# A change to a kernel

A Trainium2 kernel in Tile for eight cores. Each change is traced through the code before it is run; then its result is given, and at the end why.

## The inputs

From the reference program:

~~~python
D_MODEL = 1024
BATCH = 1
SEQ = 256
DEPTH = 2
PLE_DIM = 256
D_FF = 2752
M_HEADS = 4
M_HEAD_DIM = 256
M_WIDTH = M_HEADS * M_HEAD_DIM
M_CHUNK = 64
CONV_K = 4
A_Q_HEADS = 16
A_KV_HEADS = 4
A_HEAD_DIM = 64
A_GROUP = A_Q_HEADS // A_KV_HEADS
A_WIDTH = A_Q_HEADS * A_HEAD_DIM
A_KV_WIDTH = A_KV_HEADS * A_HEAD_DIM
WINDOW = 128
A_BLOCK = 128
EPS = 1e-6
N_IN = 4 * M_WIDTH + 2 * M_HEADS + A_WIDTH + 2 * A_KV_WIDTH + 2 * D_MODEL
kernel_name = "hybrid_mlstm_swa_macaron_ple"
_drawn_inputs = setup_float32
def setup_float32(seed: int = 0) -> dict:
    key = jax.random.key(0)
    ks = jax.random.split(key, 32)
    def w(k, fan_in, fan_out, scale=1.0):
        return jax.random.normal(k, (DEPTH, fan_in, fan_out), jnp.float32) * (scale * fan_in ** -0.5)
    def gain(k, n):
        return 1.0 + 0.05 * jax.random.normal(k, (DEPTH, n), jnp.float32)
    f_bias = jnp.linspace(3.0, 6.0, M_HEADS, dtype=jnp.float32)[None, :] + 0.1 * jax.random.normal(ks[10], (DEPTH, M_HEADS), jnp.float32)
    return {
        "x": jax.random.normal(ks[0], (BATCH, SEQ, D_MODEL), jnp.float32),
        "p": jax.random.normal(ks[1], (DEPTH, BATCH, SEQ, PLE_DIM), jnp.float32),
        "ffn1_norm": gain(ks[2], D_MODEL),
        "ffn1_w_gate": w(ks[3], D_MODEL, D_FF),
        "ffn1_w_up": w(ks[4], D_MODEL, D_FF),
        "ffn1_w_down": w(ks[5], D_FF, D_MODEL, 0.5),
        "mix_norm": gain(ks[6], D_MODEL),
        "w_in": w(ks[7], D_MODEL, N_IN),
        "m_conv_w": jax.random.normal(ks[8], (DEPTH, CONV_K, 2 * M_WIDTH), jnp.float32) * (CONV_K ** -0.5),
        "m_conv_b": 0.02 * jax.random.normal(ks[9], (DEPTH, 2 * M_WIDTH), jnp.float32),
        "m_igate_b": 0.1 * jax.random.normal(ks[11], (DEPTH, M_HEADS), jnp.float32),
        "m_fgate_b": f_bias,
        "m_out_norm": gain(ks[12], M_WIDTH),
        "a_q_norm": gain(ks[13], A_HEAD_DIM),
        "a_k_norm": gain(ks[14], A_HEAD_DIM),
        "a_sinks": 0.5 * jax.random.normal(ks[15], (DEPTH, A_Q_HEADS), jnp.float32),
        "w_branch_m": w(ks[16], M_WIDTH, D_MODEL),
        "w_branch_a": w(ks[17], A_WIDTH, D_MODEL),
        "w_out": w(ks[18], D_MODEL, D_MODEL, 0.5),
        "ffn2_norm": gain(ks[19], D_MODEL),
        "ffn2_w_gate": w(ks[20], D_MODEL, D_FF),
        "ffn2_w_up": w(ks[21], D_MODEL, D_FF),
        "ffn2_w_down": w(ks[22], D_FF, D_MODEL, 0.5),
        "ple_norm": gain(ks[23], D_MODEL),
        "ple_gate_w": w(ks[24], D_MODEL, D_MODEL),
        "ple_proj_w": w(ks[25], PLE_DIM, D_MODEL, 0.5),
    }
def setup_float32(seed=0):
    import zlib
    import numpy as np
    out = dict(_drawn_inputs(seed))
    spreads = {}
    factors = {'ffn1_norm': 3.786,
     'mix_norm': 3.174,
     'm_conv_b': 46.192,
     'm_igate_b': 200.0,
     'm_out_norm': 5.676,
     'a_q_norm': 8.0,
     'a_k_norm': 8.0,
     'a_sinks': 56.852,
     'ffn2_norm': 4.157,
     'ple_norm': 37.663}
    for name, (base, spread) in spreads.items():
        noise = np.random.default_rng([zlib.crc32(name.encode()), seed]).standard_normal(out[name].shape)
        drawn = base * np.exp(spread * noise) if base else spread * noise
        out[name] = __import__('jax').numpy.asarray(drawn.astype(out[name].dtype))
    for name, factor in factors.items():
        out[name] = (out[name] * factor).astype(out[name].dtype)
    return out
def setup_inputs():
    return {k: jnp.asarray(v).astype(jnp.bfloat16) for k, v in setup_float32(0).items()}
~~~

## The kernel

This version passes the check below.

~~~python
import math
import concourse.bass as bass
from concourse import mybir
BF = mybir.dt.bfloat16
HF = mybir.dt.float16
F32 = mybir.dt.float32
AF = mybir.ActivationFunctionType
ALU = mybir.AluOpType
AX = mybir.AxisListType
GROUP = [list(range(8))]
ALL = ("core_a", "core_b", "hbm")
PAIR = ("core_a", "core_b")
P = 128
T = 256
KC = 8
EPS = 1e-6
HALF = (slice(0, 128), slice(128, 256))
def input_shard_spec():
    return {
        "ffn1_w_gate": (None, None, ALL),
        "ffn1_w_up": (None, None, ALL),
        "ffn1_w_down": (None, ALL, None),
        "mix_norm": (None, ALL),
        "m_igate_b": (None, PAIR),
        "m_fgate_b": (None, PAIR),
        "m_out_norm": (None, ALL),
        "a_sinks": (None, ALL),
        "w_branch_m": (None, None, ALL),
        "w_branch_a": (None, None, ALL),
        "w_out": (None, None, ALL),
        "ffn2_norm": (None, ALL),
        "ffn2_w_gate": (None, None, ALL),
        "ffn2_w_up": (None, None, ALL),
        "ffn2_w_down": (None, ALL, None),
        "ple_norm": (None, ALL),
        "ple_gate_w": (None, None, ALL),
        "ple_proj_w": (None, None, ALL),
    }
def kernel(tc, ins, outs):
    nc = tc.nc
    pid = nc.sync.partition_id()
    head = nc.sync.snap(pid // 2)
    with (
        tc.sbuf_pool(name="const", bufs=1) as cp,
        tc.sbuf_pool(name="wts", bufs=1) as wp,
        tc.sbuf_pool(name="exch", bufs=1) as xp,
        tc.sbuf_pool(name="work", bufs=2) as kp,
        tc.psum_pool(name="ps", bufs=1) as pp,
    ):
        Kernel(tc, nc, ins, outs, pid, head, cp, wp, xp, kp, pp).run()
class Kernel:
    def __init__(self, tc, nc, ins, outs, pid, head, cp, wp, xp, kp, pp):
        self.tc, self.nc, self.ins, self.outs = tc, nc, ins, outs
        self.pid, self.head = pid, head
        self.cp, self.wp, self.xp, self.kp, self.pp = cp, wp, xp, kp, pp
    def const(self, name, shape, dt):
        return self.cp.tile(shape, dt, name=name, tag=name)
    def work(self, name, shape, dt, bufs=2):
        if name in ("it", "ft", "ab", "lf", "nm"):
            return self.kp.tile(shape, dt, name=name, tag="rowf", bufs=3)
        if name in ("am", "d2", "hm", "ma", "mm", "tp", "pls", "gz"):
            return self.kp.tile(shape, dt, name=name, tag="f32", bufs=4)
        if name in ("hb", "ho"):
            return self.kp.tile(shape, dt, name=name, tag={"hb": "hg", "ho": "sq"}[name], bufs=2)
        if name in ("aqk", "ar", "tg", "asq", "qn", "act", "hmb", "ha", "mg", "e2"):
            bufs = 1
        return self.kp.tile(shape, dt, name=name, tag=name, bufs=bufs)
    def psA(self, name, dt=F32, shape=None):
        return self.pp.tile(shape or [P, 512], dt, name=name, tag="A", bufs=4)
    def psB(self, name, dt=F32, shape=None):
        return self.pp.tile(shape or [P, 512], dt, name=name, tag="B", bufs=3)
    def psS(self, name, dt=F32, shape=None):
        return self.pp.tile(shape or [P, 512], dt, name=name, tag="S", bufs=1)
    def run(self):
        nc, tc = self.nc, self.tc
        self.h = self.const("hres", [P, T], F32)
        self.last = None
        mine = nc.tensor.partition_id()
        self.mate = nc.tensor.snap(nc.s_assert_within(mine // 2 * 4 + 1 - mine, 0, 7, skip_runtime_bounds_check_because="the index with its lowest bit flipped stays below 8"))
        self.load_x()
        self.plan()
        self.need("f1", 0)
        self.need("f1d", 0)
        self.early_params()
        for n in ("qk", "aqk", "if"):
            self.need("mix" + n, 0)
        self.late_params()
        self.consts()
        self.pend = []
        self.sem_i = self.hi = self.ai = 0
        self.shared = {}
        with tc.collective(replica_groups=GROUP, shared_outs=self.exchange_tiles(), sems=60) as cc:
            self.cc = cc
            eng = mybir.EngineType
            guard = tc.manual_schedule(engines={eng.PE, eng.Activation, eng.DVE, eng.Pool})
            guard.__enter__()
            self.pool_params()
            self.first_input()
            self.masks()
            for L in range(2):
                self.ffn(L, "f1", 2 + L)
                self.mix(L, 4 + L)
                self.ffn(L, "f2", 6 + L)
                self.ple(L, 1 if L == 0 else None)
            guard.__exit__(None, None, None)
    def table(self, name):
        self.nc.scalar.preload_act_table_set({"silu": "silu_and_others", "ln": "natural_log_exp_and_others"}[name])
    def mm(self, *a, **k):
        self.last = self.nc.tensor.matmul(*a, **k)
        return self.last
    def warm(self, n):
        if n <= 0:
            return
        pw = self.psS("wm")
        for _ in range(n):
            self.nc.tensor.matmul(pw[:], self.wz[:, 0:P], self.wz[:], start=True, stop=True)
    def emit(self, gate):
        key, cost, fn = self.queue.pop(0)
        d = fn()
        if gate is not None:
            self.tc.add_manual_dep(d.ins, gate.ins.name, mybir.DependencyInfo(mybir.DependencyClass.Sync, mybir.DependencyReason.DATA), reason="weight load pacing")
        return cost
    def pump(self, us, gate=None):
        self.credit = min(self.credit + us, 6.0)
        while self.queue and self.credit > 0.5 * self.queue[0][1]:
            self.credit -= self.emit(gate or self.last)
    def need(self, nm, L):
        while any(q[0] == (nm, L) for q in self.queue):
            self.emit(self.last)
        return self.W[{"mix": "mix", "pps": "ple", "f1d": "f1", "f2d": "f2"}.get(nm[:3], nm), L]
    def plan(self):
        nc, ins = self.nc, self.ins
        pid, head = self.pid, self.head
        self.W, self.queue, self.credit = {}, [], 0.0
        W = self.W
        def lazy(key, name, shape, bufs=2):
            def get():
                d = W.setdefault(key, {})
                if name not in d:
                    d[name] = self.wtile(name, shape, bufs)
                return d[name]
            return get
        def add(key, cost, out, src):
            self.queue.append((key, cost, lambda: nc.sync.dma_start(out=out(), in_=src())))
        def ffn(L, nm, key):
            key = (key, L)
            wg, wu, wd = lazy(key, "wg", [P, KC, 344]), lazy(key, "wu", [P, KC, 344]), lazy(key, "wd", [P, 3, 1024])
            for t, n in ((wg, "_w_gate"), (wu, "_w_up")):
                for k in (0, 4):
                    add(key, 1.0, lambda t=t, k=k: t()[:, k : k + 4, :], lambda n=n, k=k: ins[nm + n][L].rearrange("(k p) f -> p k f", p=P)[:, k : k + 4, :])
            d = ins[nm + "_w_down"]
            kd = (key[0] + "d", L)
            for m in range(2):
                add(kd, 0.75, lambda m=m: wd()[:, m, :], lambda m=m: d[L, m * P : (m + 1) * P, :])
            add(kd, 0.5, lambda: wd()[0:88, 2, :], lambda: d[L, 256:344, :])
        def mix(L):
            key = ("mix", L)
            win = ins["w_in"]
            def sub(n):
                return ("mix" + n, L)
            def sl(s, t, c0, off, n, cost, ks=(0, 8)):
                add(sub(s), cost, lambda: t()[:, ks[0] : ks[1], c0 : c0 + n], lambda: win[L, :, bass.ds(off, n)].rearrange("(k p) f -> p k f", p=P)[:, ks[0] : ks[1], :])
            qk = lazy(key, "wqk", [P, KC, 256])
            for o in range(2):
                sl("qk", qk, o * P, pid * P + o * 1024, P, 1.4)
            aqk = lazy(key, "waqk", [P, KC, 256])
            sl("aqk", aqk, 0, pid * P + 4104, P, 1.4)
            t = lazy(key, "wifr", [P, KC, 8])
            add(sub("if"), 0.45, lambda: t()[:], lambda: win[L, :, 4096:4104].rearrange("(k p) f -> p k f", p=P))
            g = lazy(key, "wgt", [P, KC, 384])
            sl("aqj", aqk, 128, head * 64 + 5128, 64, 0.8)
            for k in (0, 4):
                sl("o", g, 0, pid * P + 3072, P, 0.7, (k, k + 4))
            v = lazy(key, "wv", [P, KC, 320])
            sl("v", v, 0, pid * P + 2048, P, 1.4)
            sl("v", v, 128, head * 512 + 2176 - pid * P, P, 1.4)
            sl("v", v, 256, head * 64 + 5384, 64, 0.8)
            b = lazy(key, "wb", [P, 3, KC, P])
            half = ((0, 4), (4, 8))
            def br(o, n):
                for k, e in half:
                    add(sub("b"), 0.73, lambda k=k, e=e: b()[:, o, k:e], lambda k=k, e=e: ins[n][L].rearrange("(k p) f -> p k f", p=P)[:, k:e, :])
            for ks in half:
                sl("g", g, 256, pid * P + 6664, P, 0.73, ks)
            for ks in half:
                sl("g", g, 128, pid * P + 5640, P, 0.73, ks)
            br(0, "w_branch_m")
            br(1, "w_branch_a")
            br(2, "w_out")
        def ple(L):
            key = ("ple", L)
            wg, wp, pn = lazy(key, "wpg", [P, KC, P]), lazy(key, "wpp", [P, 2, P]), lazy(key, "pn", [P, 2, T])
            kp = ("pps", L)
            add(kp, 0.4, lambda: pn()[:], lambda: ins["p"][L, 0].rearrange("(a p) f -> p a f", p=P))
            add(kp, 0.4, lambda: wp()[:], lambda: ins["ple_proj_w"][L].rearrange("(k p) f -> p k f", p=P))
            return lambda: add(key, 1.4, lambda: wg()[:], lambda: ins["ple_gate_w"][L].rearrange("(k p) f -> p k f", p=P))
        for L in range(2):
            ffn(L, "ffn1", "f1")
            mix(L)
            rest = ple(L)
            ffn(L, "ffn2", "f2")
            rest()
    def share(self, L, name, shape, dt, init=None, bufs=1):
        key = (L, name)
        if key not in self.shared:
            t = self.work(name, shape, dt, bufs=bufs)
            if init is not None:
                init(t)
            self.shared[key] = t
        return self.shared[key]
    def consts(self):
        nc = self.nc
        self.identf = self.const("identf", [P, P], F32)
        self.wz = self.const("wz", [P, 512], BF)
        nc.vector.memset(self.wz[:], 0.0)
        self.ident = self.const("ident", [P, P], BF)
        nc.gpsimd.memset(self.ident[:], 1.0)
        nc.gpsimd.affine_select(self.ident[:], self.ident[:], pattern=[[-1, P]], compare_op=ALU.is_equal, fill=0.0, base=0, channel_multiplier=1)
        nc.vector.tensor_copy(self.identf[:], self.ident[:])
        self.identh = self.const("identh", [P, P], HF)
        nc.vector.tensor_copy(self.identh[:], self.ident[:])
        self.ones = self.const("ones", [P, P], BF)
        nc.vector.memset(self.ones[:], 1.0)
        self.inv_d = self.const("inv_d", [8, 1], BF)
        nc.vector.memset(self.inv_d[:], 1.0 / 1024)
        self.blk = self.const("blk", [P, P], BF)
        nc.vector.memset(self.blk[:], 0.0)
        nc.vector.memset(self.blk[0:64, 0:64], 1.0 / 64)
        nc.vector.memset(self.blk[64:128, 64:128], 1.0 / 64)
        self.nhalf = self.const("nhalf", [P, 2], F32)
        nc.vector.memset(self.nhalf[:], -0.5)
        self.epsc = self.const("epsc", [P, 1], F32)
        nc.vector.memset(self.epsc[:], EPS)
        self.inv8 = self.const("inv8", [8, P], BF)
        nc.vector.memset(self.inv8[:], 1.0 / 1024)
        self.eps8 = self.const("eps8", [8, P], BF)
        nc.vector.memset(self.eps8[:], EPS / 1024)
        self.eps2 = self.const("eps2", [P, 1], F32)
        nc.vector.memset(self.eps2[:], EPS * EPS)
        self.lneps = self.const("lneps", [1, 1], F32)
        nc.vector.memset(self.lneps[:], math.log(EPS))
        self.onerow = self.const("onerow", [1, T], F32)
        nc.vector.memset(self.onerow[:], 1.0)
        self.rcm = self.const("rcm", [33, T], F32)
        nc.vector.memset(self.rcm[:], 0.0)
        nc.vector.memset(self.rcm[32:33, :], -1.0)
        self.rgo = self.const("rgo", [33, T], F32)
        nc.vector.memset(self.rgo[:], 0.0)
        nc.vector.memset(self.rgo[0:1, :], 1.0)
        self.onerowb = self.const("onerowb", [1, P], BF)
        nc.vector.memset(self.onerowb[:], 1.0)
    def masks(self):
        nc = self.nc
        self.maskT = self.const("maskT", [P, P], BF)
        nc.gpsimd.memset(self.maskT[:], 0.0)
        nc.gpsimd.affine_select(self.maskT[:], self.maskT[:], pattern=[[1, P]], compare_op=ALU.is_ge, fill=-1e30, base=0, channel_multiplier=-1)
        self.maskA = self.const("maskA", [P, 2, P], BF)
        nc.gpsimd.memset(self.maskA[:], 0.0)
        nc.gpsimd.affine_select(self.maskA[:, 0, :], self.maskA[:, 0, :], pattern=[[1, P]], compare_op=ALU.is_gt, fill=-1e30, base=0, channel_multiplier=-1)
        nc.gpsimd.affine_select(self.maskA[:, 1, :], self.maskA[:, 1, :], pattern=[[-1, P]], compare_op=ALU.is_ge, fill=-1e30, base=0, channel_multiplier=1)
    def exchange_tiles(self):
        xp = self.xp
        n = 3
        self.hT = [xp.tile([P, KC, T], HF, name=f"hT{i}", tag=f"hT{i}") for i in range(n)]
        self.st = [xp.tile([8, T], BF, name=f"st{i}", tag=f"st{i}") for i in range(n)]
        self.a2a = [xp.tile([P, KC, T], HF, name=f"a2a{i}", tag=f"a2a{i}") for i in range(2)]
        self.hmG = xp.tile([P, KC, T], HF, name="hmG", tag="hmG")
        self.haG = xp.tile([P, KC, T], HF, name="haG", tag="haG")
        self.mgG = xp.tile([P, KC, T], HF, name="mgG", tag="mgG")
        self.qkG = xp.tile([P, 8, 2, T], HF, name="qkG", tag="qkG")
        self.outG = xp.tile([P, 2, KC, P], BF, name="outG", tag="outG")
        return [t[:] for t in [*self.hT, *self.st, *self.a2a, self.hmG, self.haG, self.mgG, self.qkG, self.outG]]
    def sem(self):
        s = self.cc.sems[self.sem_i]
        self.sem_i += 1
        return s
    def gather(self, dst, src, pat="R p f -> S p R f", **kw):
        s = self.sem()
        kw = kw or {"repeat": pat}
        inc = self.cc.remote_dma_broadcast_einops(dst, src, remote_sem=s, **kw)
        self.cc.wait_inc(s, inc, acquire=[dst])
    def load_x(self):
        nc = self.nc
        x = self.ins["x"]
        self.xa = self.kp.tile([P, 2, 1024], BF, name="xa", tag="dn", bufs=1)
        for a in range(2):
            nc.sync.dma_start(out=self.xa[:, a, :], in_=x[0, a * P : (a + 1) * P, :])
        self.xo = self.const("xo", [P, 2, P], BF)
        self.prow = self.const("prow", [10, P], BF)
        self.frow = self.const("frow", [8, P], BF)
        ins = self.ins
        nc.scalar.dma_start(out=self.frow[:], in_=ins["ffn1_norm"][0].rearrange("(k p) -> k p", p=P))
        self.crow = self.const("crow", [10, 2 * P], BF)
    def pool_params(self):
        nc, ins = self.nc, self.ins
        for i, n in enumerate(("mix_norm", "ffn2_norm", "ple_norm", "m_out_norm")):
            nc.gpsimd.dma_start(out=self.prow[2 + 2 * i : 4 + 2 * i, :], in_=ins[n][:, :])
        self.arow = self.const("arow", [4, P], BF)
        for i, n in enumerate(("a_q_norm", "a_k_norm")):
            nc.gpsimd.dma_start(out=self.arow[2 * i : 2 * i + 2, 0:64], in_=ins[n][:, :])
        self.sinkb = self.const("sink_b", [P, 4], BF)
        nc.gpsimd.dma_start(out=self.sinkb[:], in_=ins["a_sinks"][:, :].flatten()[None, :].to_broadcast([P, 4]))
        self.gbb = self.const("gb_b", [1, 4], BF)
        nc.gpsimd.dma_start(out=self.gbb[:, 0:2], in_=ins["m_igate_b"][:, :].rearrange("l o -> o l"))
        nc.gpsimd.dma_start(out=self.gbb[:, 2:4], in_=ins["m_fgate_b"][:, :].rearrange("l o -> o l"))
    def early_params(self):
        nc, ins = self.nc, self.ins
        nc.sync.dma_start(out=self.prow[0:2, :], in_=ins["ffn1_norm"][:, bass.ds(self.pid * P, P)])
        nc.sync.dma_start(out=self.xo[:], in_=ins["x"][0, :, bass.ds(self.pid * P, P)].rearrange("(a p) f -> p a f", p=P))
    def late_params(self):
        nc, ins = self.nc, self.ins
        for o in range(2):
            nc.sync.dma_start(out=self.crow[0:8, o * P : (o + 1) * P], in_=ins["m_conv_w"][:, :, bass.ds(self.pid * P + o * 1024, P)].rearrange("l j c -> (l j) c"))
            nc.sync.dma_start(out=self.crow[8:10, o * P : (o + 1) * P], in_=ins["m_conv_b"][:, bass.ds(self.pid * P + o * 1024, P)])
    def first_input(self):
        nc = self.nc
        xT = self.xT = self.hT[2]
        self.warm(7)
        self.gf = self.const("gf", [P, 8], F32)
        pw = self.psS("pgf", BF, [P, 8])
        nc.tensor.transpose(pw[:], self.frow[:], self.ident[0:8, 0:8])
        nc.vector.tensor_copy(self.gf[:], pw[:])
        self.xms = self.const("xms", [P, 2], F32)
        self.table("silu")
        junk = self.kp.tile([P, 1024], BF, name="junk", tag="sc", bufs=2)
        for a in range(2):
            nc.scalar.activation(junk[:], self.xa[:, a, :], AF.Square, scale=1.0 / 32, accum_out=self.xms[:, a : a + 1])
        for half in range(2):
            pt = self.psA("xtp", BF, [P, 4, T])
            for a in range(2):
                for k in range(4):
                    kk = half * 4 + k
                    nc.tensor.transpose(pt[:, k, a * P : (a + 1) * P], self.xa[:, a, kk * P : (kk + 1) * P], self.ident[:])
            for k in range(4):
                kk = half * 4 + k
                if kk in (4, 6):
                    nc.scalar.activation(xT[:, kk, :], pt[:, k, :], AF.Copy, scale=self.gf[:, kk : kk + 1])
                else:
                    nc.vector.tensor_scalar(xT[:, kk, :], pt[:, k, :], self.gf[:, kk : kk + 1], None, ALU.mult)
    def params_a(self):
        nc = self.nc
        pw = self.psB("pgp", BF, [P, 16])
        nc.tensor.transpose(pw[:, 0:10], self.prow[:], self.ident[0:10, 0:10])
        pt = self.psB("pt", BF, [P, T])
        for a in range(2):
            nc.tensor.transpose(pt[:, a * P : (a + 1) * P], self.xo[:, a, :], self.ident[:])
        self.gp = self.const("gp", [P, 10], F32)
        nc.vector.tensor_copy(self.gp[:], pw[:, 0:10])
        nc.vector.tensor_copy(self.h[:], pt[:])
        self.gph = self.const("gph", [P, 8], F32)
        nc.vector.tensor_scalar(self.gph[:], self.gp[:, 0:8], 0.5, None, ALU.mult)
        self.g_mo = self.const("g_mo", [P, 2], F32)
        nc.vector.tensor_scalar(self.g_mo[:], self.gp[:, 8:10], 0.5, None, ALU.mult)
    def params_b(self):
        nc = self.nc
        pc = self.psA("pcw", BF, [P, 2, 16])
        for i in range(2):
            nc.tensor.transpose(pc[:, i, 0:10], self.crow[:, i * P : (i + 1) * P], self.ident[0:10, 0:10])
        self.cwp = self.const("cwp", [P, 2, 10], F32)
        nc.vector.tensor_copy(self.cwp[:], pc[:, :, 0:10])
    def params_c(self):
        nc = self.nc
        pw = self.psS("pga", BF, [P, 16])
        nc.tensor.transpose(pw[:, 10:14], self.arow[:], self.ident[0:4, 0:4])
        self.ga = self.const("ga", [P, 4], F32)
        nc.vector.tensor_copy(self.ga[:], pw[:, 10:14])
    def pool_consts(self):
        nc = self.nc
        nc.gpsimd.tensor_copy(self.arow[:, 64:128], self.arow[:, 0:64])
        self.sink = self.const("sink", [P, 4], F32)
        nc.gpsimd.tensor_copy(self.sink[:], self.sinkb[:])
        self.nsink = self.const("nsink", [P, 4], F32)
        nc.gpsimd.tensor_scalar(self.nsink[:], self.sink[:], -1.0, None, ALU.mult)
        self.gb = self.const("gb", [1, 4], F32)
        nc.gpsimd.tensor_copy(self.gb[:], self.gbb[:])
    def conv_diag(self, L):
        nc = self.nc
        dg = self.wp.tile([P, 2, 4, P], BF, name="dg", tag="dg", bufs=1)
        for i in range(2):
            for j in range(4):
                nc.vector.tensor_scalar(dg[:, i, j, :], self.ident[:], self.cwp[:, i, 4 * L + j : 4 * L + j + 1], None, ALU.mult)
        return dg
    def wtile(self, name, shape, bufs):
        return self.wp.tile(shape, BF, name=name, tag=name, bufs=bufs)
    def pre_h(self, gi):
        if gi is None:
            return None
        hgp = self.work("hgp", [P, T], F32, bufs=1)
        self.nc.vector.tensor_scalar(hgp[:], self.h[:], self.gp[:, gi : gi + 1], None, ALU.mult)
        return hgp
    def send_h(self, x, src, hgp, gi):
        nc = self.nc
        ts = HALF[x]
        i = self.hi % 3
        hg = self.work("hg", [P, P], HF)
        self.hg = nc.vector.scalar_tensor_tensor(hg[:], src, self.gph[:, gi : gi + 1], hgp[:, ts], ALU.mult, ALU.add)
        self.gather(self.hT[i][:, :, ts], hg[:])
        nc.vector.scalar_tensor_tensor(self.h[:, ts], src, 0.5, self.h[:, ts], ALU.mult, ALU.add)
        sq = self.work("sq", [P, P], BF)
        nc.scalar.activation(sq[:], self.h[:, ts], AF.Square)
        self.hi += x
        return sq, i
    def send_st(self, x, sq):
        nc = self.nc
        ts = HALF[x]
        sq, i = sq
        ps = self.psS("pst", F32, [1, P])
        nc.tensor.matmul(ps[:], self.ones[:, 0:1], sq[:], start=True, stop=True)
        row = self.work("row", [1, P], BF)
        nc.scalar.activation(row[:], ps[:], AF.Copy)
        self.gather(self.st[i][:, ts], row[:], pat="R p f -> S (R p) f")
    def defer(self, x, sq):
        self.pend.append((x, sq))
    def flush(self):
        for x, sq in self.pend:
            self.send_st(x, sq)
        self.pend = []
    def recv(self):
        i = (self.hi - 1) % 3
        return self.hT[i], self.st[i]
    def rstd_col(self, x, st, k=1.0):
        nc = self.nc
        rcol = self.work("rcol", [P, 1], F32, bufs=4)
        vc = self.work("vc", [P, 1], F32)
        if st is None:
            nc.vector.tensor_scalar(vc[:], self.xms[:, x : x + 1], EPS, None, ALU.add)
        else:
            ps = self.psA("pcol", F32, [P, 1])
            self.mm(ps[:], st[:, HALF[x]], self.inv_d[:], start=True, stop=True)
            nc.vector.tensor_scalar(vc[:], ps[:], k, k * EPS, ALU.mult, ALU.add)
        nc.gpsimd.tensor_tensor(rcol[:], vc[:], self.nhalf[:, 0:1], ALU.pow)
        return rcol
    def ffn(self, L, nm, gnext):
        nc = self.nc
        w = self.need(nm, L)
        wg, wu = w["wg"], w["wu"]
        if (nm, L) == ("f1", 0):
            hT, st = self.xT, None
        else:
            hT, st = self.recv()
        a2a = self.a2a[self.ai % 2]
        self.ai += 1
        act = self.work("act", [P, 3, T], HF)
        def proj(wt, x, tag, pump):
            ps = (self.psB if wt is wg else self.psA)(tag, F32, [P, 344])
            for k in range(KC):
                self.mm(ps[:], hT[:, k, HALF[x]], wt[:, k, :], start=(k == 0), stop=(k == 7))
                if k == 3:
                    if x == 0:
                        self.flush()
                    if (nm, L) != ("f1", 0):
                        self.pump(pump)
            return ps
        def glu(pg, pu, rcol):
            sg = self.work("sg", [P, 344], HF)
            nc.scalar.activation(sg[:], pg[:], AF.Silu, scale=rcol[:])
            at = self.work("t1", [P, 344], HF)
            nc.vector.scalar_tensor_tensor(at[:], pu[:], rcol[:], sg[:], ALU.mult, ALU.mult)
            return at
        def turn(x, at):
            ts = HALF[x]
            pt = self.psB("ptr", HF, [P, 3, P])
            for m in range(3):
                mw = 128 if m < 2 else 88
                nc.tensor.transpose(pt[0:mw, m, :], at[:, m * P : m * P + mw], self.identh[:])
            nc.vector.tensor_copy(act[:, 0:2, ts], pt[:, 0:2, :])
            nc.scalar.activation(act[0:88, 2, ts], pt[0:88, 2, :], AF.Copy)
        if nm == "f2":
            self.pump(2.1)
        pg0 = proj(wg, 0, "pgg", 2.1 if nm == "f1" else 0.0)
        r0 = self.rstd_col(0, st)
        pu0 = proj(wu, 0, "pgu", 2.0)
        a0 = glu(pg0, pu0, r0)
        pg1 = proj(wg, 1, "pgg", 2.0)
        r1 = self.rstd_col(1, st)
        turn(0, a0)
        pu1 = proj(wu, 1, "pgu", 1.6)
        a1 = glu(pg1, pu1, r1)
        dn = self.work("dn", [P, 2, KC, P], HF, 1)
        wd = self.need(nm + "d", L)["wd"]
        if (nm, L) == ("f1", 0):
            self.pool_consts()
        for x in range(2):
            ts = HALF[x]
            pd = [self.psA(f"pd{i}", F32, [P, 4, P]) for i in range(2)]
            for m in range(3):
                mw = 128 if m < 2 else 88
                for c in range(KC):
                    self.mm(pd[c // 4][:, c % 4, :], wd[0:mw, m, c * P : (c + 1) * P], act[0:mw, m, ts], start=(m == 0 and c % 4 == 0), stop=(m == 2), skip_group_check=True)
                if x == 0 and m == 1:
                    turn(1, a1)
            nc.vector.tensor_copy(dn[:, x, 0:4, :], pd[0][:])
            ev = nc.scalar.activation(dn[:, x, 4:8, :], pd[1][:], AF.Copy)
            self.gather(a2a[:, :, ts], dn[:, x], rearrange="R p S f -> S p R f")
            if (nm, L) == ("f1", 0):
                self.credit = 0.0
                self.pump(0.7, ev)
                if x == 1:
                    self.params_a()
        hgp = self.pre_h(gnext)
        self.warm(2)
        self.hop("po", lambda x, k: (self.ident[:], a2a[:, k, HALF[x]]), hgp, gnext, pump=0.7 if (nm, L) == ("f1", 0) else 0.0)
    def hop(self, name, operands, hgp, gnext, late=False, pump=0.0):
        sq, sq0 = None, None
        for x in range(2):
            po = self.psB(name, F32, [P, P])
            for k in range(KC):
                lhs, rhs = operands(x, k)
                self.mm(po[:], lhs, rhs, start=(k == 0), stop=(k == 7))
            sq = self.send_h(x, po[:], hgp, gnext)
            if x == 0:
                sq0 = sq
                if pump:
                    self.pump(pump, self.hg)
            if x == late:
                self.warm(3 if x == 0 else 0)
                self.send_st(0, sq0)
        self.defer(1, sq)
    def prep_mix(self, L):
        nc = self.nc
        self.need("mixif", L)
        self.need("mixaqk", L)
        w = self.need("mixaqj", L)
        head = nc.gpsimd.snap(nc.gpsimd.partition_id() // 2)
        nc.gpsimd.memset(w["waqk"][:, :, 192:256], 0.0)
        for i in range(2):
            nc.gpsimd.tensor_copy(w["waqk"][:, :, 192 + 32 * i : 193 + 32 * i], w["wifr"][:, :, bass.ds(head + 4 * i, 1)])
    def mix(self, L, gnext):
        nc = self.nc
        hT, st = self.recv()
        w = self.need("mixaqk", L)
        Ls = slice(L, L + 1)
        W = lambda n, s, d, b=2: self.work(n, s, d, bufs=b)
        z = W("z", [P, 2, T + 3], HF, 1)
        nc.vector.memset(z[:, :, 0:3], 0.0)
        qk = W("qkT", [P, 2, T], HF, 1)
        v = W("vv", [P, 2, 320], HF, 1)
        kn = W("kn", [64, T], HF, 1)
        rB = W("rB", [1, T], F32, 1)
        rcm, rgo = self.rcm, self.rgo
        if L == 0:
            self.params_b()
        dg = self.conv_diag(L)
        hgp = self.pre_h(gnext)
        gz = W("gz3", [P, 3, T], HF, 1)
        tg = W("tg", [P, 3, T], HF)
        def proj(ps, wt, c0):
            for k in range(KC):
                self.mm(ps, wt[:, k, c0 : c0 + P], hT[:, k, :], start=(k == 0), stop=(k == 7))
        def gmm(i):
            pg = self.psA("pg3", F32, [P, T])
            proj(pg[:], w["wgt"], i * P)
            return pg
        def gev(i, pg):
            nc.vector.tensor_tensor(gz[:, i, :], pg[:], R[:], ALU.mult)
            nc.scalar.activation(tg[:, i, :], gz[:, i, :], AF.Tanh, scale=0.5)
        self.need("mixqk", L)
        self.need("mixo", L)
        pzs = [self.psB("pz", F32, [P, T]) for i in range(2)]
        pg0 = self.psB("pg3", F32, [P, T])
        paq = [None, None]
        rcol = W("rcol2", [P, 2], F32)
        vc = W("vc2", [P, 2], F32)
        asq = W("asq", [P, 2, T], BF)
        R = W("R", [P, T], F32, 1)
        def part(ps, wt, c0, x, ks=range(KC)):
            for k in ks:
                self.mm(ps[:, HALF[x]], wt[:, k, c0 : c0 + P], hT[:, k, HALF[x]], start=(k == 0), stop=(k == 7))
        def stat(x):
            pcol = self.psA("pcol", F32, [P, 1])
            self.mm(pcol[:], st[:, HALF[x]], self.inv_d[:], start=True, stop=True)
            nc.vector.tensor_scalar(vc[:, x : x + 1], pcol[:], EPS, None, ALU.add)
            nc.gpsimd.tensor_tensor(rcol[:, x : x + 1], vc[:, x : x + 1], self.nhalf[:, 0:1], ALU.pow)
        def spread(x):
            self.mm(pr[:, HALF[x]], rcol[:, x : x + 1].to_broadcast([P, P]), self.identf[:], start=True, stop=True)
        part(pzs[0], w["wqk"], 0, 0)
        stat(0)
        part(pzs[1], w["wqk"], P, 0, range(0, 4))
        self.flush()
        part(pzs[1], w["wqk"], P, 0, range(4, 8))
        pr = self.psS("pr", F32, [P, T])
        spread(0)
        part(pg0, w["wgt"], 0, 0)
        self.credit = 0.0
        self.pump(3.0)
        self.prep_mix(L)
        part(pzs[0], w["wqk"], 0, 1)
        stat(1)
        part(pzs[1], w["wqk"], P, 1)
        paq = [self.psA("paq", F32, [P, T]) for i in range(2)]
        for k in range(KC):
            self.mm(paq[1][:], w["waqk"][:, k, P : 2 * P], hT[:, k, :], start=(k == 0), stop=(k == 7))
            if k == 3:
                spread(1)
        part(pg0, w["wgt"], 0, 1)
        nc.scalar.activation(R[:], pr[:], AF.Copy)
        nc.scalar.activation(asq[:, 1, :], paq[1][:], AF.Square)
        for i in range(2):
            nc.vector.tensor_tensor(z[:, i, 3 : 3 + T], pzs[i][:], R[:], ALU.mult)
        ift = W("ift", [33, T], F32, 1)
        nc.vector.tensor_tensor(ift[:], paq[1][64:97, :], R[64:97], ALU.mult)
        nc.vector.tensor_tensor(gz[:, 0, :], pg0[:], R[:], ALU.mult)
        if L == 0:
            self.params_c()
        self.need("mixv", L)
        ft = W("ft", [1, T], F32)
        nc.vector.tensor_scalar(ft[:], ift[32:33, :], self.gb[:, 2 + L : 3 + L], None, ALU.add)
        ab = W("ab", [1, T], F32)
        nc.vector.scalar_tensor_tensor(ab[:], ft[:], -1.0, ft[:], ALU.mult, ALU.max)
        nc.vector.tensor_scalar(ft[:], ft[:], 0.0, None, ALU.min)
        nc.vector.tensor_scalar(ift[0:1, :], ift[0:1, :], self.gb[:, Ls], None, ALU.add)
        for i in range(2):
            pcv = self.psB("pcv", F32, [P, T])
            for j in range(4):
                self.mm(pcv[:], dg[:, i, j, :], z[:, i, j : j + T], start=(j == 0), stop=(j == 3))
            nc.scalar.activation(qk[:, i, :], pcv[:], AF.Silu, bias=self.cb(L, i))
        nc.scalar.activation(tg[:, 0, :], gz[:, 0, :], AF.Tanh, scale=0.5)
        proj(paq[0][:], w["waqk"], 0)
        nc.vector.tensor_copy(asq[:, 0, :], paq[0][:])
        nc.vector.tensor_tensor(asq[:, 0, :], asq[:, 0, :], paq[0][:], ALU.mult)
        nc.vector.tensor_scalar(tg[:, 0, :], tg[:, 0, :], 1.0, None, ALU.add)
        self.pump(3.5)
        self.table("ln")
        self.gather(self.qkG[:].rearrange("p r i t -> p r (i t)"), qk[:].rearrange("p i t -> p (i t)"))
        nc.scalar.activation(ab[:], ab[:], AF.Exp, scale=-1.0)
        nc.scalar.activation(ab[:], ab[:], AF.Ln, bias=1.0)
        def vproj(a):
            pv = self.psB("pv", F32, [P, 320])
            for k in range(KC):
                self.mm(pv[:], hT[:, k, HALF[a]], w["wv"][:, k, :], start=(k == 0), stop=(k == 7))
            return pv
        pvs = [vproj(0)]
        pss = self.psB("pss", F32, [P, 2, T])
        for i in range(2):
            self.mm(pss[:, i, :], self.eps8[:], st[:], start=(i == 0), stop=False, skip_group_check=True)
        for i in range(2):
            self.mm(pss[:, i, :], self.blk[:], asq[:, i, :], start=False, stop=True, skip_group_check=True)
        self.pump(1.5)
        ar = W("ar", [P, 2, T], F32)
        nc.scalar.activation(ar[:], pss[:], AF.Ln, bias=self.eps2[:])
        nc.scalar.activation(ar[:], ar[:], AF.Exp, scale=-0.5)
        pvs.append(vproj(1))
        for a in range(2):
            nc.scalar.activation(v[:, a, :], pvs[a][:], AF.Copy, scale=rcol[:, a : a + 1])
        self.pump(2.0)
        nc.vector.tensor_tensor_scan(rB[:], ft[:], ab[:], 0.0, ALU.add, ALU.subtract)
        nc.vector.tensor_tensor(rcm[0:1, :], ift[0:1, :], rB[:], ALU.subtract)
        nc.vector.tensor_tensor_scan(rgo[32:33, :], self.onerow[:], rcm[0:1, :], 0.0, ALU.mult, ALU.max)
        qn = W("qn", [64, 2, T], HF)
        nc.vector.scalar_tensor_tensor(kn[:], paq[1][0:64, :], self.ga[0:64, 2 + L : 3 + L], ar[0:64, 1, :], ALU.mult, ALU.mult)
        for e in range(2):
            es = slice(e * 64, (e + 1) * 64)
            nc.vector.scalar_tensor_tensor(qn[:, e, :], paq[0][es, :], self.ga[es, L : L + 1], ar[es, 0, :], ALU.mult, ALU.mult)
        nm = W("nm", [1, T], F32)
        nc.gpsimd.tensor_copy(nm[:], rgo[32:33, :])
        nc.gpsimd.tensor_tensor(nm[:], nm[:], rB[:], ALU.add)
        nc.gpsimd.tensor_scalar(nm[:], nm[:], -28.0, None, ALU.max)
        pG = self.psA("pG", F32, [P, 3, P])
        for i in (0, 2):
            self.mm(pG[:, i, :], self.ident[:], self.maskT[:], start=(i == 0), stop=False, skip_group_check=True)
        pscs = []
        def psc_mask(a):
            psc = self.psA("psc", F32, [P, 2, (a + 1) * P])
            pscs.append(psc)
            mk = self.maskA[:, 1 - a : 2, :]
            for e in range(2):
                self.mm(psc[:, e, :], self.ident[:], mk, start=(e == 0), stop=False, skip_group_check=True)
        def psc_mm(a):
            for e in range(2):
                self.mm(pscs[a][:, e, :], qn[:, e, HALF[a]], kn[:, 0 : (a + 1) * P], start=False, stop=True, skip_group_check=True)
        psc_mask(0)
        pSs, Pms = [], []
        for x in range(2):
            pS = self.psB("pS", F32, [P, 2, P])
            for j in range(x + 1):
                self.mm(pS[:, j, :], qk[:, 1, HALF[j]], qk[:, 0, HALF[x]], start=(j == 0), stop=False, skip_group_check=True)
            pSs.append(pS)
        mate = bass.ds(self.mate, 1)
        for x in range(2):
            for j in range(x + 1):
                self.mm(pSs[x][:, j, :], self.qkG[:, mate, 1, HALF[j]].squeeze(1), self.qkG[:, mate, 0, HALF[x]].squeeze(1), start=False, stop=True, skip_group_check=True)
        for i, (a, b) in enumerate(((0, 0), (0, 1), (1, 1))):
            self.mm(pG[:, i, :], rcm[:, HALF[a]], rgo[:, HALF[b]], start=False, stop=True, skip_group_check=True)
        psc_mm(0)
        psc_mask(1)
        psc_mm(1)
        self.warm(1)
        am = W("am3", [P, 3, P], F32, 1)
        nc.scalar.activation(am[:], pG[:], AF.Exp)
        e2 = W("e2", [1, T], BF)
        nc.scalar.activation(e2[:], nm[:], AF.Exp, scale=-2.0, bias=self.lneps[:])
        self.pump(2.3)
        for x in range(2):
            Pm = W("Pm", [P, 2, P], HF)
            nc.vector.scalar_tensor_tensor(Pm[:, 0 : x + 1, :], pSs[x][:, 0 : x + 1, :], 0.0625, am[:, x : 2 * x + 1, :], ALU.mult, ALU.mult)
            Pms.append(Pm)
        scs = {}
        def soft(a):
            nk = a + 1
            psc = pscs[a]
            mx = W("mx", [P, 2], F32)
            nc.vector.tensor_reduce(mx[:], psc[:], AX.X, ALU.max)
            cols = slice(2 * L, 2 * L + 2)
            nmx = W("nmx", [P, 2], F32)
            nc.vector.scalar_tensor_tensor(nmx[:], mx[:], -0.125, self.nsink[:, cols], ALU.mult, ALU.min)
            es_ = W("es_", [P, 2], F32)
            nc.vector.tensor_tensor(es_[:], self.sink[:, cols], nmx[:], ALU.add)
            pe = W("pe", [P, 2, nk * P], F32)
            rs = W("rs", [P, 2], F32)
            scs[a] = (nk, pe, rs, es_)
            softs[a] = (psc, nmx)
        softs = {}
        def soft_act(a):
            nk, pe, rs, es_ = scs[a]
            psc, nmx = softs[a]
            for e in range(2):
                nc.scalar.activation(pe[:, e, :], psc[:, e, :], AF.Exp, bias=nmx[:, e : e + 1], scale=0.125, accum_out=rs[:, e : e + 1])
            nc.scalar.activation(es_[:], es_[:], AF.Exp)
        pTs = {}
        def probs(a):
            nk, pe, rs, es_ = scs[a]
            if a == 0:
                self.rs_fin(rs, es_)
            pb = W("pb", [P, 2, nk * P], HF)
            for e in range(2):
                nc.vector.tensor_scalar(pb[:, e, :], pe[:, e, :], rs[:, e : e + 1], None, ALU.mult)
            pTs[a] = (nk, pb)
        def probs_tr(a):
            nk, pb = pTs[a]
            ptp = self.psB("ptp", HF, [P, 2, 2, P])
            for e in range(2):
                for n in range(nk):
                    nc.tensor.transpose(ptp[:, e, n, :], pb[:, e, n * P : (n + 1) * P], self.identh[:])
            pTs[a] = (nk, ptp)
        def probs_out(a):
            nk, ptp = pTs[a]
            pT = W("pT", [P, 2, 2, P], HF)
            nc.vector.tensor_copy(pT[:, :, 0:nk, :], ptp[:, :, 0:nk, :])
            pTs[a] = (nk, pT)
        hms, sqns, d2s, pns = [], [], [], []
        soft(0)
        soft_act(0)
        soft(1)
        for x in range(2):
            Pm = Pms[x]
            pn = self.psA("pn", F32, [P, 3, P])
            for i in range(3):
                for j in range(x + 1):
                    lhs = v[:, j, i * P : (i + 1) * P] if i < 2 else self.ones[:]
                    self.mm(pn[:, i, :], lhs, Pm[:, j, :], start=(j == 0), stop=(j == x))
            sqn = W("sqn", [P, 2, P], BF)
            nc.scalar.activation(sqn[:], pn[:, 0:2, :], AF.Square, scale=1.0 / 16)
            d2 = W("d2", [P, P], F32)
            nc.scalar.activation(d2[:], pn[:, 2, :], AF.Square, scale=1e-3)
            self.warm(1)
            pns.append(pn)
            sqns.append(sqn)
            d2s.append(d2)
        soft_act(1)
        probs(0)
        self.warm(1)
        hmb = W("hmb", [P, 2, P], HF)
        for x in range(2):
            pq = self.psB("pq", F32, [P, 2, P])
            self.mm(pq[:, 1, :], self.onerowb[:], e2[:, HALF[x]], start=True, stop=True, skip_group_check=True)
            for i in range(2):
                self.mm(pq[:, 0, :], self.ones[:], sqns[x][:, i, :], start=False, stop=(i == 1), skip_group_check=True)
            d2 = d2s[x]
            nc.vector.tensor_tensor(d2[:], d2[:], pq[:, 1, :], ALU.max)
            nc.vector.scalar_tensor_tensor(d2[:], d2[:], 1e-19, pq[:, 0, :], ALU.max, ALU.add)
            nc.scalar.activation(d2[:], d2[:], AF.Ln)
            nc.scalar.activation(d2[:], d2[:], AF.Exp, scale=-0.5)
        for x in range(2):
            hm1 = W("hm1", [P, P], F32)
            nc.vector.scalar_tensor_tensor(hm1[:], pns[x][:, 0, :], self.g_mo[:, Ls], tg[:, 0, HALF[x]], ALU.mult, ALU.mult)
            hms.append(hm1)
        self.table("silu")
        self.rs_fin(*scs[1][2:])
        self.hm_out(0, hmb, hms[0], d2s[0])
        probs(1)
        self.hm_out(1, hmb, hms[1], d2s[1])
        probs_tr(0)
        self.need("mixg", L)
        pg2 = gmm(2)
        pg1 = gmm(1)
        probs_tr(1)
        probs_out(0)
        probs_out(1)
        ha = W("ha", [P, 2, P], HF)
        for a in range(2):
            nk, pT = pTs[a]
            pha = self.psB("pha", F32, [P, P])
            for e in range(2):
                for n in range(nk):
                    self.mm(pha[e * 64 : (e + 1) * 64, :], v[:, n, 256:320], pT[:, e, n, :], start=(n == 0), stop=(n == nk - 1))
            nc.vector.tensor_copy(ha[:, a, :], pha[:])
            self.gather(self.haG[:, :, HALF[a]], ha[:, a, :])
        gev(1, pg1)
        gev(2, pg2)
        self.pump(1.05)
        self.need("mixb", L)
        mms = []
        for x in range(2):
            ts = HALF[x]
            pm = self.psB("pm", F32, [P, P])
            for k in range(KC):
                self.mm(pm[:], w["wb"][:, 0, k, :], self.hmG[:, k, ts], start=(k == 0), stop=(k == 7))
            mm = W("mm", [P, P], F32)
            nc.vector.scalar_tensor_tensor(mm[:], tg[:, 1, ts], 1.0, pm[:], ALU.add, ALU.mult)
            mms.append(mm)
        plT = self.ple_tr(L)
        mg = W("mg", [P, 2, P], HF)
        for x in range(2):
            ts = HALF[x]
            pa = self.psB("pa", F32, [P, P])
            for k in range(KC):
                self.mm(pa[:], w["wb"][:, 1, k, :], self.haG[:, k, ts], start=(k == 0), stop=(k == 7))
            ma = W("ma", [P, P], F32)
            nc.vector.scalar_tensor_tensor(ma[:], tg[:, 2, ts], 1.0, pa[:], ALU.add, ALU.mult)
            nc.vector.tensor_tensor(mg[:, x, :], mms[x][:], ma[:], ALU.add)
            self.gather(self.mgG[:, :, ts], mg[:, x, :])
        self.ple_proj(L, plT)
        self.warm(2)
        self.hop("po2", lambda x, k: (w["wb"][:, 2, k, :], self.mgG[:, k, HALF[x]]), hgp, gnext, True)
    def rs_fin(self, rs, es_):
        self.nc.vector.tensor_tensor(rs[:], rs[:], es_[:], ALU.add)
        self.nc.vector.reciprocal(rs[:], rs[:])
    def hm_out(self, x, hmb, hm1, d2):
        self.nc.vector.tensor_tensor(hmb[:, x, :], hm1[:], d2[:], ALU.mult)
        self.gather(self.hmG[:, :, HALF[x]], hmb[:, x, :])
    def cb(self, L, i):
        return self.cwp[:, i, 8 + L : 9 + L]
    def ple_tr(self, L):
        nc = self.nc
        w = self.need("pps", L)
        wp, pn = w["wpp"], w["pn"]
        pT = self.kp.tile([P, 2, T], BF, name="plT", tag="asq", bufs=1)
        ptp = self.psB("pltp", BF, [P, 2, T])
        for f in range(2):
            for a in range(2):
                nc.tensor.transpose(ptp[:, f, a * P : (a + 1) * P], pn[:, a, f * P : (f + 1) * P], self.ident[:])
        nc.vector.tensor_copy(pT[:], ptp[:])
        return pT
    def ple_proj(self, L, pT):
        nc = self.nc
        wp = self.W["ple", L]["wpp"]
        pl = self.psB("pl", F32, [P, 2, P])
        for x in range(2):
            for f in range(2):
                self.mm(pl[:, x, :], pT[:, f, HALF[x]], wp[:, f, :], start=(f == 0), stop=(f == 1))
        pls = self.pls = self.kp.tile([P, 2, P], HF, name="plsb", tag="plsb", bufs=1)
        nc.vector.tensor_copy(pls[:], pl[:])
    def ple(self, L, gnext):
        nc = self.nc
        w = self.need("ple", L)
        wg, pls = w["wpg"], self.pls
        hT, st = self.recv()
        def proj(x):
            pg = self.psB("plg", F32, [P, P])
            for k in range(KC):
                self.mm(pg[:], hT[:, k, HALF[x]], wg[:, k, :], start=(k == 0), stop=(k == 7))
            return pg
        def gate(x, pg, rcol):
            tp = self.work("tp", [P, P], F32)
            nc.scalar.activation(tp[:], pg[:], AF.Tanh, scale=rcol[:])
            t2 = self.work("t2", [P, P], HF if gnext is not None else F32)
            nc.vector.scalar_tensor_tensor(t2[:], tp[:], 1.0, pls[:, x, :], ALU.add, ALU.mult)
            return t2
        pg0 = proj(0)
        r0 = self.rstd_col(0, st, 4.0)
        self.flush()
        hgp = self.pre_h(gnext)
        t0 = gate(0, pg0, r0)
        self.warm(2)
        pg1 = proj(1)
        if gnext is None:
            pht = self.psA("pht", F32, [P, 2, P])
            for x in range(2):
                nc.tensor.transpose(pht[:, x, :], self.h[:, HALF[x]], self.identf[:])
        def turn(t2):
            pt = self.psB("ptl", HF, [P, P])
            nc.tensor.transpose(pt[:], t2[:], self.identh[:])
            return pt
        if gnext is None:
            r1 = self.rstd_col(1, st, 4.0)
            self.finish(0, t0, pht)
            self.finish(1, gate(1, pg1, r1), pht)
            return
        p0 = turn(t0)
        r1 = self.rstd_col(1, st, 4.0)
        s0 = self.send_h(0, p0[:], hgp, gnext)
        self.pump(0.8, self.hg)
        self.warm(5)
        t1 = gate(1, pg1, r1)
        p1 = turn(t1)
        s1 = self.send_h(1, p1[:], hgp, gnext)
        self.send_st(0, s0)
        self.defer(1, s1)
    def finish(self, x, t2, pht):
        nc = self.nc
        ho = self.work("ho", [P, P], BF)
        nc.vector.scalar_tensor_tensor(ho[:], t2[:], 0.5, pht[:, x, :], ALU.mult, ALU.add)
        self.gather(self.outG[:, x, :, :], ho[:])
        nc.sync.dma_start(out=self.outs[0][0, HALF[x], :], in_=self.outG[:, x, :, :].rearrange("p r f -> p (r f)"))
~~~

## The check

Each version is built for the chip and then run in the instruction-level simulator with its race detector on. The run must end, and the outputs must be finite and agree with the reference within bounds. A version can fail by a data race, a semaphore race, a deadlock, NaN or inf, wrong values, a read of memory that it has not written, or a refusal by the build. The simulator fills memory that was never written with NaN and refuses most reads of bytes that still belong to an earlier tile. Tile gives a tile its slot at its first write; tiles of one tag take their slots in the order in which the code first writes them, while other ready work may be reordered; a deadlock over slots is found when the kernel is built.

## Change 1, to the kernel above

~~~diff
--- before.py
+++ after.py
@@ -75,8 +75,6 @@
         nc, tc = self.nc, self.tc
         self.h = self.const("hres", [P, T], F32)
         self.last = None
-        mine = nc.tensor.partition_id()
-        self.mate = nc.tensor.snap(nc.s_assert_within(mine // 2 * 4 + 1 - mine, 0, 7, skip_runtime_bounds_check_because="the index with its lowest bit flipped stays below 8"))
         self.load_x()
         self.plan()
         self.need("f1", 0)
@@ -94,6 +92,8 @@
             eng = mybir.EngineType
             guard = tc.manual_schedule(engines={eng.PE, eng.Activation, eng.DVE, eng.Pool})
             guard.__enter__()
+            mine = nc.tensor.partition_id()
+            self.mate = nc.tensor.snap(nc.s_assert_within(mine // 2 * 4 + 1 - mine, 0, 7, skip_runtime_bounds_check_because="the index with its lowest bit flipped stays below 8"))
             self.pool_params()
             self.first_input()
             self.masks()
@@ -499,7 +499,7 @@
                     self.params_a()
         hgp = self.pre_h(gnext)
         self.warm(2)
-        self.hop("po", lambda x, k: (self.ident[:], a2a[:, k, HALF[x]]), hgp, gnext, pump=0.7 if (nm, L) == ("f1", 0) else 0.0)
+        self.hop("po", lambda x, k: (self.ident[:], a2a[:, k, HALF[x]]), hgp, gnext)
     def hop(self, name, operands, hgp, gnext, late=False, pump=0.0):
         sq, sq0 = None, None
         for x in range(2):
@@ -540,8 +540,6 @@
         rcm, rgo = self.rcm, self.rgo
         if L == 0:
             self.params_b()
-        dg = self.conv_diag(L)
-        hgp = self.pre_h(gnext)
         gz = W("gz3", [P, 3, T], HF, 1)
         tg = W("tg", [P, 3, T], HF)
         def proj(ps, wt, c0):
@@ -555,7 +553,6 @@
             nc.vector.tensor_tensor(gz[:, i, :], pg[:], R[:], ALU.mult)
             nc.scalar.activation(tg[:, i, :], gz[:, i, :], AF.Tanh, scale=0.5)
         self.need("mixqk", L)
-        self.need("mixo", L)
         pzs = [self.psB("pz", F32, [P, T]) for i in range(2)]
         pg0 = self.psB("pg3", F32, [P, T])
         paq = [None, None]
@@ -575,24 +572,32 @@
             self.mm(pr[:, HALF[x]], rcol[:, x : x + 1].to_broadcast([P, P]), self.identf[:], start=True, stop=True)
         part(pzs[0], w["wqk"], 0, 0)
         stat(0)
+        dg = self.conv_diag(L)
         part(pzs[1], w["wqk"], P, 0, range(0, 4))
         self.flush()
         part(pzs[1], w["wqk"], P, 0, range(4, 8))
         pr = self.psS("pr", F32, [P, T])
         spread(0)
-        part(pg0, w["wgt"], 0, 0)
         self.credit = 0.0
-        self.pump(3.0)
+        if L:
+            part(pg0, w["wgt"], 0, 0)
+            self.pump(3.0)
+        else:
+            self.pump(3.5)
+            self.warm(2)
         self.prep_mix(L)
         part(pzs[0], w["wqk"], 0, 1)
         stat(1)
+        hgp = self.pre_h(gnext)
         part(pzs[1], w["wqk"], P, 1)
         paq = [self.psA("paq", F32, [P, T]) for i in range(2)]
         for k in range(KC):
             self.mm(paq[1][:], w["waqk"][:, k, P : 2 * P], hT[:, k, :], start=(k == 0), stop=(k == 7))
             if k == 3:
                 spread(1)
-        part(pg0, w["wgt"], 0, 1)
+        self.need("mixo", L)
+        for x in range(L, 2):
+            part(pg0, w["wgt"], 0, x)
         nc.scalar.activation(R[:], pr[:], AF.Copy)
         nc.scalar.activation(asq[:, 1, :], paq[1][:], AF.Square)
         for i in range(2):
~~~

### Trace

1. The diff, in order.
 (a) `mine` and `self.mate` move from the top of `run` to just after `guard.__enter__()`: a TensorE register value, no buffer.
 (b) `ffn` no longer passes `pump=0.7` to `hop` for (f1, 0): up to one weight DMA fewer there.
 (c) In `mix`, `conv_diag` and `pre_h` leave the top: tiles `dg` (bufs 1) and `hgp` (bufs 1).
 (d) `self.need("mixo", L)` leaves the top: tile `wgt`.
 (e) `conv_diag` now follows `stat(0)`.
 (f) At L = 1, the early `part(pg0, ...)` and `pump(3.0)` stay. At L = 0, they become `pump(3.5)` and `warm(2)`: PSUM tag "S".
 (g) `pre_h` now follows `stat(1)`.
 (h) `need("mixo", L)` now follows the `paq[1]` loop, then `for x in range(L, 2)` writes `pg0`: tag "B".

2. Hunk (a). Is `self.mate` read before it is set? The only reader is `mate = bass.ds(self.mate, 1)` in `mix`, called after the guard is entered. The value is mine // 2 * 4 + 1 - mine: core 0 gives 1, core 1 gives 0, core 6 gives 7, core 7 gives 6. Nothing in the definition changed; closed.

3. Hunks (b), (d) and (f): is `wgt` loaded before TensorE reads it? The early `part(pg0, w["wgt"], 0, 0)` at L = 1 now comes before `need("mixo", 1)`, so if the queue had not reached it, the name would be missing or half the k blocks unwritten. The credit decides this, so it is run by hand.
 Before `ffn(0)`, everything through `mixif` of layer 0 is emitted. The two gathers of (f1, 0) each set credit 0 and pump 0.7: the first emits aqj (0.7 > 0.4), the second emits o1 (0.7 > 0.35), leaving o2 at the front with credit 0.
 In `mix(0)`, `pump(3.5)` emits o2 (2.8 left), v1 (1.4), v2 (0). `need("mixo", 0)` then has nothing to emit, and both `part` calls for `pg0` come after both o loads of `wgt`. Layer 0 is covered.

4. The credit continues to layer 1. `need("mixv")` emits v3. `pump(3.5)` emits four g and one b, credit -0.15; 1.5 gives two b, -0.11; 2.0 gives three b, -0.30; 2.3 gives both pps and one f2 load, 0.2; 1.05 gives another f2 load, 0.25.
 `ffn(0, f2)` needs the other two; `pump(2.1)` emits the three f2d, leaving 0.35. Its proj pumps 0, 2.0, 2.0, 1.6 emit ple and f1 of layer 1 first (-0.05), f1 second and third (-0.05), f1 fourth and the first f1d (-0.2). `ple(0)` pumps 0.8 and emits the second f1d (-0.15).
 `ffn(1, f1)` pumps 2.1: third f1d, qk1 (0.05). 2.0: qk2 (0.65, short of aqk's 0.7). 2.0: aqk, if, aqj (0). 1.6: o1, o2 (0.2). So both o loads of layer 1 are traced before `mix(1)` begins, and the early `part` reads only columns of `wgt` that these two loads have written. Closed by the 1.6 pump in `pu1`.

5. DMA gates. `pump(3.5)` with no gate hangs o2, v1 and v2 on `self.last`, which is the matmul of `spread(0)`. That matmul depends on `rcol` column 0 and `identf`, not on those weights, so the gates make no ring. `warm` calls `nc.tensor.matmul` directly and leaves `self.last` alone.

6. Hunks (c), (e), (g): readers of the moved tiles. `dg` is first read by the `pcv` matmuls, much later; `cwp` comes from `params_b()`, still called earlier at L = 0. `hgp` is first read in the final `hop`; `self.h` was last written by `send_h` of the preceding hop, and `flush` only forms row sums from `sq`. Both moves keep writer before reader. The neighbours on VectorE are `stat`'s `vc` operations, on which neither tile depends.

7. Tag "B", bufs 3: `pz`, `pz`, `pg3`. With `pg0` first written later at L = 0, the order of first writes is still pz, pz, pg3, and the next "B" tile is `pcv`, after all three have readers placed. Within `pg0`, x = 0 fills columns 0 to 127 and x = 1 fills 128 to 255. Each group's k = 7 closes before the other's first matmul, so clearing the written bits loses no partial sum, as the Trainium skill's PSUM page describes for a group's first matmul. Closed.

8. Tag "S". `psS` says `tag="S", bufs=1`: one slot for every tile made by it. Members near here are `pst` (from `flush`), `pr`, and `wm` from `warm`. At L = 0 the TensorE order is:
 - `flush` writes `pst`; its `row` copy reads it and frees the slot.
 - `spread(0)` writes `pr[:, 0:128]`: `pr` takes the one slot.
 - `warm(2)`: n = 2, so `pw = self.psS("wm")` and two matmuls into it.
 - `part(pzs[0], ..., 1)`, `stat(1)`, `part(pzs[1], ..., 1)`, the `paq[1]` loop, with `spread(1)` at k = 3, which writes `pr[:, 128:256]`.
 - ScalarE then does `nc.scalar.activation(R[:], pr[:], AF.Copy)`.
 When does `pr` give the slot back? Only after all its accessors, the last being the R copy, which reads both halves and needs `spread(1)`.

9. Can `wm` get a slot before that? Its first matmul needs `pr` released; release needs the R copy; that needs `spread(1)`; and `spread(1)` stands behind the `wm` matmul in TensorE's code order. TensorE is listed in `tc.manual_schedule(engines={eng.PE, ...})`, so its order is the written one and `spread(1)` is not moved ahead. The Trainium skill's TensorE page adds that only weight loads are pulled ahead and matmuls stay in program order. The ring is closed: `wm` waits for `pr`, and `pr` waits for work behind `wm`.
 Could another path escape it? `warm` returns early only for n <= 0; the branch is Python's `if L`, taken as false for layer 0 on every core. The former code had no `psS` call between `spread(0)` and the R copy: `stat` uses `psA`, and `prep_mix` uses no PSUM. So the collision is new.

10. Other `warm` calls: `self.warm(2)` before `hop` and `warm(3)` inside it come when no "S" tile is held open, since `pst` is written and read at once. At L = 1 the branch has no `warm`, so that layer is unaffected.

11. Weighing. Weight order, moved tiles and `pg0` all close. The single-slot ring at layer 0 does not depend on timing: with the scheduled order it is met on every build, before any value is computed. The forecast is a deadlock over the "S" slot, to be found when the kernel is built.

Verdict before the run: it deadlocks (chance of passing: 3 in 100).

### Result

The version deadlocked.

~~~text
concourse.bass_interp.DeadlockException: Deadlock detected!
Tile wm_526 (needed by I-527, InstMatmult from kernel.py::116) is waiting for a slot of tag 'S' of pool 'ps' (bufs=1); all of that tag's slots are held by pr_520.
If the tiles on a line above must be live at the same time, raise bufs= for their tag or give some of them another tag.
Core 0, ins I-528, InstMatmult from kernel.py::116 deadlocked waiting for instruction I-527, InstMatmult from kernel.py::116 to start in instruction I-528
Core 0, ins I-534, InstMatmult from kernel.py::109 deadlocked waiting for instruction I-528, InstMatmult from kernel.py::116 to start in instruction I-534
Core 0, ins I-535, InstMatmult from kernel.py::109 deadlocked waiting for instruction I-534, InstMatmult from kernel.py::109 to start in instruction I-535
Core 0, ins I-536, InstMatmult from kernel.py::109 deadlocked waiting for instruction I-535, InstMatmult from kernel.py::109 to start in instruction I-536
Core 0, ins I-543, InstMatmult from kernel.py::109 deadlocked waiting for instruction I-541, InstMatmult from kernels/tile_own_0
~~~

## Trying a fix

Step 9 found this ring. `wm_526` is the tile of `warm(2)`, I-527 and I-528 its two matmuls, and `pr_520` the holder of the single "S" slot; the matmuls from line 109 queue behind. The message is cut in its last line. The warming must precede `spread(0)`, `pr`'s first write.

~~~diff
--- before.py
+++ after.py
@@ -577,4 +577,5 @@
         self.flush()
         part(pzs[1], w["wqk"], P, 0, range(4, 8))
+        self.warm(0 if L else 2)
         pr = self.psS("pr", F32, [P, T])
         spread(0)
@@ -585,5 +586,4 @@
         else:
             self.pump(3.5)
-            self.warm(2)
         self.prep_mix(L)
         part(pzs[0], w["wqk"], 0, 1)
~~~

The first writes on tag "S" become `pst`, `wm`, `pr`. The `row` copy frees `pst`, and `wm` is done after its two matmuls, so neither waits for later TensorE work. No slot is added, and `self.last` is still the matmul of `spread(0)` when `pump(3.5)` takes its gate. At L = 1 nothing is warmed. The remaining risk is a second fault among the moved loads, which the build never reached; the recounted credits and tile orders show none. Chance of passing: 93 in 100.

The patched version passed the check.

The run confirms that the slot order was the fault and that no second one hid behind it for the check; no chip ran it. The patch cures the fault and keeps the two warm matmuls, but they no longer fill the place after `pump(3.5)`. "The warming must precede `spread(0)`" is too strong: a `warm(2)` after the R copy would also find the slot free. The moved tiles were not tested alone.

## Why change 1 failed

The deciding rule is that a tile takes its slot at its first write, which the check states, and returns it only after its last accessor, which is not stated there but agrees with the message. Before the change no `psS` tile was written between `spread(0)` and the R copy, so `pr` could stay open across `prep_mix` and the `part` calls there. `wm` has no reader, so ahead of `pr` it gives the slot back by itself.

On a chip. The build stops while the instructions are being ordered, so no program exists and nothing reaches a chip.

The trace in hindsight. The forecast was right. Steps 8 and 9 decided it, and both hold. Recounted, the credits of steps 3 and 4 agree: `pump(3.5)` goes 2.8, 1.4, 0, and at layer 1 the 1.6 pump leaves 0.2 after both o loads. Step 10 does not list every `warm` call; `mix` and `ple` have others, with no open "S" tile. The deadlock alone settles nothing about the moved tiles or `pg0`; the patched version keeps those edits and passes, in the simulator.

To carry over. When a call that writes a new tile of a shared tag is moved or added, check whether every slot of that tag is then held by a tile whose remaining reads or writes are queued behind the new write, or depend on work queued behind it.
